# A change to a kernel

A Trainium2 kernel in raw Bass. Each change is traced through the code before it is run; then its result is given, and at the end why.

## The inputs

From the reference program:

~~~python
D_MODEL = 1024
BATCH = 1
SEQ = 256
DEPTH = 2
CHUNK = 64
GDN_HEADS = 8
GDN_DK = 128
GDN_DV = 128
GDN_CONV = 4
GDN_QK = GDN_HEADS * GDN_DK
GDN_V = GDN_HEADS * GDN_DV
GDN_IN = 2 * GDN_QK + 2 * GDN_V + 2 * GDN_HEADS
GDN_DT_MIN = 1e-3
GDN_DT_MAX = 1e-1
S5_GROUP = 16
S5_GROUPS = D_MODEL // S5_GROUP
S5_STATE = 64
S5_DT_MIN = 1e-3
S5_DT_MAX = 1e-1
D_FF = 11 * D_MODEL // 4
N_EXPERTS = 8
TOP_K = 2
D_FF_EXPERT = D_FF // 2
N_EVEN = (DEPTH + 1) // 2
N_ODD = DEPTH // 2
ALPHA = (2 * DEPTH) ** 0.25
BETA_INIT = (8 * DEPTH) ** -0.25
LN_EPS = 1e-5
NORM_EPS = 1e-6
DEPTH_2 = 1
PLE_DIM = 256
CONV_WIDTH = D_MODEL // 2
CONV_HEADS = 8
CONV_K = 3
SGU_WIDTH = D_MODEL // 2
SGU_HEADS = 8
SGU_HEAD_DIM = SGU_WIDTH // SGU_HEADS
CHUNK_2 = 128
MIX_WIDTH = CONV_WIDTH + SGU_WIDTH
IN_PROJ_WIDTH = 3 * CONV_WIDTH + 2 * SGU_WIDTH
N_GROUPS = 4
EXPERTS_PER_GROUP = 8
TOP_K_INNER = 2
D_EXPERT = D_MODEL // 2
EPS = 1e-6
_drawn_inputs = setup_inputs
def setup_inputs(seed=0):
    out = dict(first_inputs(seed))
    for name, value in second_inputs(seed + 1).items():
        if name != "x":
            out[name + "_2"] = value
    return out
def setup_inputs(seed=0):
    import zlib
    import numpy as np
    out = dict(_drawn_inputs(seed))
    spreads = {}
    factors = {'gdn_norm_g': 2.873,
     's5_lam_re': 8.0,
     's5_b_re': 3.083,
     's5_c_re': 3.142,
     'moe_b_router': 8.0,
     'g_sgu_2': 3.185,
     'b_group_2': 6.615,
     'b_router_2': 3.582,
     'g_ple_2': 7.891}
    for name, (base, spread) in spreads.items():
        noise = np.random.default_rng([zlib.crc32(name.encode()), seed]).standard_normal(out[name].shape)
        drawn = base * np.exp(spread * noise) if base else spread * noise
        out[name] = jnp.asarray(drawn.astype(out[name].dtype))
    for name, factor in factors.items():
        out[name] = (out[name] * factor).astype(out[name].dtype)
    return out
~~~

## The kernel

This version passes the check below. Parts that the changes do not touch are left out, as marked.

~~~python
from contextlib import ExitStack
from typing import NamedTuple
import numpy as np
import concourse.bass as bass
from concourse import mybir
F32 = mybir.dt.float32
F32R = mybir.dt.float32r
I32 = mybir.dt.int32
U32 = mybir.dt.uint32
ALU = mybir.AluOpType
ACT = mybir.ActivationFunctionType
AX = mybir.AxisListType
P = 128
SEQ, D = 256, 1024
HALVES, DC = SEQ // P, D // P
# ... lines 16 to 21 stand in the diff
NSTEP = SEQ // STEP
FF_E = 1408
# ... lines 24 to 27 left out
PACK, SLOTS2, FF2 = 2, 64, 512
PACKS = EXPERTS2 // PACK
CONV2_TAPS, CW, SGU_HEADS = 3, 512, 8
ALPHA = 4.0 ** 0.25
LN_EPS, NORM_EPS = 1e-5, 1e-6
UNIT = 4096
RING = 3
NEG = -1e30
U_QKV, U_Z, U_WOUT, U_FFN, U_S5IN, U_GLU, U_MOE1, U_WIN2, U_WOUT2, U_MOE2, U_PLE = (
    0, 6, 8, 10, 28, 30, 34, 106, 111, 113, 113)
DENSE_AT = {U_QKV: 0, U_Z: 6, U_WOUT: 8, U_S5IN: 10, U_GLU: 12, U_WIN2: 16, U_WOUT2: 21, U_PLE: 22}
UP_K, DOWN_C = UNIT // (PACK * 2 * FF2), UNIT // (PACK * D)
UP_UNITS, DOWN_UNITS = DC // UP_K, FF2 // P // DOWN_C
UNITS_EXPERT, UNITS_PACK = 9, UP_UNITS + DOWN_UNITS
class Chain:
    def __init__(self, sem):
        self.sem, self.n = sem, 0
    def __call__(self, eng, ins):
        self.n += 1
        ins.then_inc(self.sem, 1)
        eng.wait_ge(self.sem, self.n)
def program(nc, I, out, upto="all"):
    ctx = ExitStack()
    with ctx:
# ... lines 52 to 54 left out
        def sem(name):
            if name not in sems:
                sems[name] = ctx.enter_context(nc.semaphore(name))
            return sems[name]
        xres = sb("xres", [P, HALVES, D])
# ... lines 60 to 67 left out
        bank = [psum[:, i, :] for i in range(8)]
# ... lines 69 to 84 left out
        stats = cs(HALVES, 2, 6)
        mv = cs(HALVES, 2)
        rstd = cs(HALVES, 1)
        rtmp = cs(HALVES, 1)
# ... lines 89 to 98 left out
        g_cols = cs(3, DC)
# ... lines 100 to 106 left out
        WORK, FFN_R_AT, K0_AT, SPLIT_AT, SPLIT = 30400, 17408, 8192, 9664, 4 * D + 4 * UNIT
        GX_AT = QKV * (2 * SEQ + TAPS - 1) + 2 * D
        GW_AT = GX_AT + 5 * 2 * D
        with nc.sbuf_tensor("sb_ring", [P, RING, UNIT], F32) as ring, \
                nc.sbuf_tensor("sb_xT", [P, DC, SEQ], F32) as xT, \
                nc.sbuf_tensor("sb_lnp", [P, 2, D], F32) as lnp, \
                nc.sbuf_tensor("sb_work", [P, WORK], F32) as work:
            pass
        ring_r = sb("ring_r", [P, RING, UNIT], F32R)
        xT_r = sb("xT_r", [P, DC, SEQ], F32R)
        lnp_r = sb("lnp_r", [P, 2, D], F32R)
        with nc.sbuf_tensor("sb_below_k0", [P, K0_AT], F32), \
                nc.sbuf_tensor("sb_k0_r", [P, D], F32R) as k0_r, \
                nc.sbuf_tensor("sb_below_ffn", [P, FFN_R_AT - K0_AT - D], F32), \
                nc.sbuf_tensor("sb_ffn_r", [P, 3 * D + 2 * SEQ], F32R) as ffn_r:
            pass
        with nc.sbuf_tensor("sb_below_gx", [P, GX_AT], F32), \
                nc.sbuf_tensor("sb_gx_r", [P, 4 * D], F32R) as gx_r, \
                nc.sbuf_tensor("sb_below_gw", [P, GW_AT - GX_AT - 4 * D], F32), \
                nc.sbuf_tensor("sb_gw_r", [P, 3, D], F32R) as gw_r:
            pass
        def rounded(name, at, *shape):
            with ExitStack() as below:
                if at > 0:
                    below.enter_context(nc.sbuf_tensor("sb_below_" + name, [P, at], F32))
                return below.enter_context(nc.sbuf_tensor("sb_" + name, [P, *shape], F32R))
        S5_TMP, X2_AT, EXTRA_AT = 21664, 3 * D, 17920
        glu_high = rounded("glu_high", 0, 3, D)
        hid_low = rounded("hid_low", FFN_R_AT + DC * SEQ, DC, SEQ)
        s5_x_low = hid_low
        mix_high = rounded("mix_high", 0, 3, D)
# ... lines 138 to 143 stand in the diff
        OUT_AT = TURNED_AT + 4 * P
        XN_AT = OUT_AT + D + HALVES * D
        sel_pair = rounded("sel_pair", SEL_AT, HALVES, 2 * P)
# ... lines 147 to 153 left out
        with nc.sbuf_tensor("sb_spare", [P, UNIT], F32) as spare:
            pass
        s5_in_high = sb("s5_in_high", [P, 4, D], F32R)
        def bc(ap, axis, n):
            a = ap.unsqueeze(axis)
            shape = list(a.shape)
            shape[axis] = n
            return a.to_broadcast(shape)
        def slot(u):
            return ring[:, u % RING, :]
        def unit_ready(pe, u):
            pe.wait_ge(sem(f"unit_loaded{u % RING}"), 16 * (u // RING + 1))
        x1_high = xT_r.rearrange("p k t -> p (k t)").rearrange("p (h d) -> p h d", h=HALVES)
        x1_low = s5_in_high[:, 0:HALVES, :]
        x6_high, x6_low = x1_high, lnp_r
        OUT_HIGH = (out_even[:, 0, :], out_odd[:, :])
# ... lines 170 to 176 stand in the diff
            eng.wait_ge(sem("phase_done"), 4 * n)
        def mm(o, lhsT, rhs, start=True, stop=True, **kw):
            return nc.tensor.matmul(o, lhsT, rhs, start=start, stop=stop, **kw)
        TSTAGE = {0: 0, 1: 1, 2: 2, 4: 3, 5: 4, 6: 5}
        D_S5IN, D_GLU, D_WIN2, D_WOUT2, D_PLE, D_END = 0, 8, 24, 44, 52, 60
# ... lines 182 to 202 left out
        def dn_high(act, p):
            unit_ready(act, dn_place(p)[0])
            if p >= 3:
                act.wait_ge(sem("dense_used"), p - 2)
            act.activation(dn_buffer(p), dn_piece(ring, p), ACT.Copy).then_inc(sem("dense_high"), 1)
        def dn_low(v, p):
            v.wait_ge(sem("dense_high"), p + 1)
            v.tensor_tensor(dn_piece(ring_r, p), dn_piece(ring, p), dn_buffer(p).bitcast(F32), ALU.subtract)\
             .then_inc(sem("dense_low"), 1)
        def dn_columns_tensor(pe, p, o, xh, xlo):
            pe.wait_ge(sem("dense_low"), p + 1)
# ... lines 214 to 219 left out
        def dn_rows_tensor(pe, p, o, xh, xlo):
            pe.wait_ge(sem("dense_low"), p + 1)
            i = dn_place(p)[1]
            wh_, wl_ = dn_buffer(p), dn_piece(ring_r, p)
            for h in range(HALVES):
                t = slice(h * P, (h + 1) * P)
                for k in range(2):
                    kk = 2 * i + k
                    mm(o[h], xh[:, kk, t], wh_[:, k, :], kk == 0, False)
                    mm(o[h], xlo[:, kk, t], wh_[:, k, :], False, False)
                    ins = mm(o[h], xh[:, kk, t], wl_[:, k, :], False, kk == DC - 1)
            ins.then_inc(sem("dense_used"), 1)
# ... lines 232 to 246 stand in the diff
                if h == 0:
# ... lines 248 to 252 left out
                for f in quarters:
                    v.scalar_tensor_tensor(xn[:, h, f], xn[:, h, f], rstd[:, h, :], lnp[:, 1, f], ALU.mult, ALU.add)\
                     .then_inc(sem("rows_normed"), 1)
                return
            v.wait_ge(sem("rstd_ready"), 2 * n + h + 1)
            if n < 7:
                v.tensor_scalar(xn[:, h, :], y[:, h, :], rstd[:, h, :], None, ALU.mult).then_inc(sem("rows_normed"), 2)
            else:
                v.scalar_tensor_tensor(xn[:, h, :], y[:, h, :], rstd[:, h, :], lnp[:, 0, :], ALU.mult, ALU.mult)\
                 .then_inc(sem("rows_normed"), 2)
# ... lines 263 to 269 stand in the diff
        def norm_root(act, n, h):
            act.wait_ge(sem("var_inv"), 2 * n + h + 1)
            act.activation(rstd[:, h, :], rtmp[:, h, :], ACT.Sqrt).then_inc(sem("rstd_ready"), 1)
        def turn_bank(n, h, q):
# ... lines 274 to 280 stand in the diff
                ins.then_inc(sem("turned"), 1)
        def turn_tensor(pe, n, xn):
            t = TSTAGE[n]
            for h in range(HALVES):
                if n > 0 or h > 0:
                    turn_half(pe, n, xn, h)
            pe.wait_ge(sem("xT_ready"), 4 * (t + 1))
            if n in (0, 1):
                pe.wait_ge(sem("xl_ready"), 4 * (n + 1))
        def turn_evacuate(eng, n, gain, dst=None):
            for h in range(HALVES):
                turn_half_evacuate(eng, n, gain, dst, h)
# ... lines 293 to 295 left out
                eng.wait_ge(sem("turned"), 4 * t + 2 * h + q + 1)
# ... lines 297 to 302 left out
                ins.then_inc(sem("xT_ready"), 1)
# ... lines 304 to 315 left out
        c2 = Carver(work, 0, QKV * (SEQ + TAPS - 1))
# ... lines 317 to 823 left out
                    v.wait_ge(sem("xT_ready"), 2 * h + q + 1)
# ... lines 825 to 996 left out
                    v.wait_ge(sem("xT_ready"), 4 + 2 * h + q + 1)
# ... lines 998 to 1337 left out
        e_hidT = ew(4, P)
        assert ew.at == OUT_AT
        e_out = ew(D)
        yacc = ew(HALVES, D)
        assert ew.at == XN_AT
        xn = ew(HALVES, D)
# ... lines 1344 to 1371 left out
                pe.wait_ge(sem("xT_ready"), 4 * t + 2 * h + 2)
# ... lines 1373 to 1407 left out
        def combine_bank(i):
            return bank[6 + i if i < 2 else 2 + i][:, :]
        iota_over = ew(P)
        gate_slot = ew(2)
        moe_end = ew.at
# ... lines 1413 to 1594 left out
        def moe1_scalar(act):
# ... lines 1596 to 1603 left out
            def outputs(e):
                act.wait_ge(ped, M1_PE[e - 1, "d2b"])
                for i in range(2):
                    act.activation(OUT_HIGH[(e - 1) % 2][:, 512 * i:512 * i + 512], bank[4 + i][:, :], ACT.Copy,
                                   scale=gate_slot[:, (e - 1) % 2:(e - 1) % 2 + 1]).then_inc(step, 1)
# ... lines 1609 to 1616 left out
            def turned(e, b):
# ... lines 1618 to 1669 left out
        def moe1_vector(v):
# ... lines 1671 to 1684 left out
            step, ped, actd = sem("m1_dve"), sem("m1_pe"), sem("m1_act")
# ... lines 1686 to 1716 left out
            def turned(e, b):
# ... lines 1718 to 1771 left out
        def combine_add(v, i):
            y = yacc[:, i // 2, 512 * (i % 2):512 * (i % 2) + 512]
            return v.tensor_tensor(y, y, combine_bank(i), ALU.add)
        def residual_vector(v, n, alpha):
            for h in range(HALVES):
                for j in range(2):
                    f = slice(512 * j, 512 * j + 512)
                    ins = v.scalar_tensor_tensor(xres[:, h, f], xres[:, h, f], alpha, yacc[:, h, f], ALU.mult, ALU.add)
                    norm_stats(v, n, xres, h, j, ins)
        HOMES2 = UNITS_PACK + 3
# ... lines 1782 to 1788 stand in the diff
                return work[:, EXTRA_AT + UNIT * i:EXTRA_AT + UNIT * (i + 1)]
            if i == 3:
# ... lines 1791 to 1804 stand in the diff
            even, more = g % 2 == 0, g % 2 == 1 and g < LAST_PACK
# ... lines 1806 to 1811 left out
        def m2_dve_names(g):
            more = g % 2 == 1 and g < LAST_PACK
# ... lines 1814 to 1820 stand in the diff
            for g in range(-1, PACKS + 1):
# ... lines 1822 to 1825 left out
        M2_PE, M2_ACT, M2_DVE = m2_counts(m2_pe_names), m2_counts(m2_act_names), m2_counts(m2_dve_names)
# ... lines 1827 to 1829 left out
        def moe2_tensor(pe):
            rank_tensor(pe, 1, mask2, EXPERTS2)
            step, actd, dved = sem("m2_pe"), sem("m2_act"), sem("m2_dve")
            def dispatch(i, first=False):
                o = packs_bank(i, first)
                for c in range(2):
                    d = slice((2 * i + c) * P, (2 * i + c + 1) * P)
                    for h in range(HALVES):
                        mm(o[:, 2 * P * c:2 * P * (c + 1)], x6_high[:, h, d], sel_pair[:, h, :], h == 0, False)
# ... lines 1839 to 1845 stand in the diff
                    mm(combine_bank(i), t, out_even[:, 1, d], False, True).then_inc(step, 1)
            def unit(g, j):
                n = UNITS_PACK * g + j
                pe.wait_ge(sem(f"m2_loaded{n % HOMES2}"), 16 * (n // HOMES2 + 1))
                return home2(n)
            def up(g, k):
                w = unit(g, k // UP_K).rearrange("p (e w k n) -> p e w k n", e=PACK, w=2, k=UP_K)
                for i in range(2):
                    for e in range(PACK):
                        r = slice(SLOTS2 * e, SLOTS2 * (e + 1))
# ... lines 1856 to 1861 stand in the diff
                dispatch(i, True)
            for g in range(PACKS):
                even, more = g % 2 == 0, g % 2 == 1 and g < LAST_PACK
                if even:
                    pe.wait_ge(actd, M2_ACT[g - 1, "xh3"])
                if g > 0:
                    pe.wait_ge(dved, M2_DVE[g - 1, "h"])
# ... lines 1869 to 1894 left out
                if more:
                    pe.wait_ge(dved, M2_DVE[g, "s1"])
# ... lines 1897 to 1901 left out
                pe.wait_ge(dved, M2_DVE[g, "h"])
                for c in range(4):
# ... lines 1904 to 1909 stand in the diff
                        for e in range(PACK):
# ... lines 1911 to 1918 stand in the diff
            for h in range(HALVES):
                act.activation(gexp[:, h, :], lg[:, h, 0:GROUPS2], ACT.Exp, bias=gw[:, h, 4:5]).then_inc(sem("group_exp"), 1)
            top2_scalar(act, 1)
            step, ped, dved = sem("m2_act"), sem("m2_pe"), sem("m2_dve")
            def gathered(g, i):
                act.wait_ge(ped, M2_PE[g, f"x{i}"])
                for c in range(2):
                    q = 2 * i + c
                    ins = act.activation(xe_packs[q // 4][:, q % 4, :], packs_bank(i, g < 0)[:, 2 * P * c:2 * P * (c + 1)], ACT.Copy,
# ... lines 1928 to 1936 stand in the diff
                gathered(-1, i)
            for g in range(PACKS):
                even, more = g % 2 == 0, g % 2 == 1 and g < LAST_PACK
                if g > 0:
                    outputs(g)
                act.wait_ge(ped, M2_PE[g, f"k{DC - 1}"])
                if g > 0:
                    act.wait_ge(dved, M2_DVE[g - 1, "h"])
# ... lines 1945 to 1954 left out
        def moe2_vector(v):
# ... lines 1956 to 1981 left out
            step, ped, actd = sem("m2_dve"), sem("m2_pe"), sem("m2_act")
# ... lines 1983 to 1988 left out
            def outputs(g):
                for i in range(2):
                    d = slice(512 * i, 512 * i + 512)
                    v.wait_ge(actd, M2_ACT[g, f"y{i}"])
# ... lines 1993 to 2005 stand in the diff
            dve_link(v, v.reciprocal(gw[:, :, 5:6], gw[:, :, 5:6]))
# ... lines 2007 to 2015 left out
            for g in range(PACKS):
# ... lines 2017 to 2020 left out
                if more:
                    v.wait_ge(ped, M2_PE[g - 1, "gs"])
                    selected(g // 2 + 1)
                v.wait_ge(actd, M2_ACT[g, "s"])
# ... lines 2025 to 2037 stand in the diff
            eng.wait_ge(sem("flag_ready"), n + 1)
            return eng.value_load(smalli[0:1, n:n + 1], min_val=0, max_val=1)
        def over_wait(eng, n, it, s):
            eng.wait_ge(sem(f"over_step{n}"), it * over_steps(n) + (1 + s))
        def overflow_sync(sp, n):
            with sp.If(over_flag(sp, n) == 1):
                loaded = sem(f"over_loaded{n}")
                if n == 0:
                    with sp.Fori(0, EXPERTS) as it:
                        for b in range(len(FF_BLOCKS)):
                            over_wait(sp, n, it, 3 + 6 * b if b > 0 else 1)
                            for i in range(3):
                                if b < 2:
                                    sp.dma_start(ring[:, i, :], I["moe1_wide"][it, ((0, 1, 4), (2, 3, 5))[b][i]]).then_inc(loaded, 16)
                                else:
                                    sp.dma_start(ring[:, i, 0:3 * D], I["moe1_last"][it, i]).then_inc(loaded, 16)
                else:
                    with sp.Fori(0, PACKS) as g:
                        for e in range(PACK):
                            over_wait(sp, n, g * PACK + e, 1)
                            for i in range(2):
                                sp.dma_start(ring[:, i, :].rearrange("p (u r) -> p u r", u=UP_UNITS),
                                             I["moe2_up"][g].rearrange("u d (e w r) -> d e w u r", e=PACK, w=2)[:, e, i])\
                                    .then_inc(loaded, 16)
                            sp.dma_start(ring[:, 2, :].rearrange("p (u r) -> p u r", u=DOWN_UNITS),
# ... lines 2063 to 2072 stand in the diff
                        for h in range(HALVES):
                            for part in x:
# ... lines 2075 to 2079 left out
                    for b, nch in enumerate(OVER_BLOCKS[n]):
                        over_wait(pe, n, it, 3 + 6 * b)
# ... lines 2082 to 2092 left out
                        over_wait(pe, n, it, 8 + 6 * b)
# ... lines 2094 to 2098 left out
                        ins.then_inc(step, 1)
                    over_wait(pe, n, it, 4 + 6 * nb)
# ... lines 2101 to 2106 stand in the diff
            with act.If(over_flag(act, n) == 1):
                with act.Fori(0, OVER_EXPERTS[n]) as it:
                    over_wait(act, n, it, 2)
                    for c in range(DC):
                        src = bank[7 - c // 4][:, (c % 4) * P:(c % 4 + 1) * P]
                        if n == 0:
                            act.activation(xeT[:, c, :], src, ACT.Copy)
                        else:
                            act.activation(xeT[:, c, :], src, ACT.Copy, scale=g_cols[:, 1, c:c + 1])
                    act.activation(selT, bank[3][:, 0:SEQ], ACT.Copy).then_inc(step, 1)
                    for b, nch in enumerate(OVER_BLOCKS[n]):
                        over_wait(act, n, it, 4 + 6 * b)
                        act.activation(e_silu[0][:, 0:nch * P], bank[0][:, 0:nch * P], ACT.Silu).then_inc(step, 1)
                    over_wait(act, n, it, 3 + 6 * nb)
# ... lines 2121 to 2131 stand in the diff
                    for h in range(HALVES):
                        v.tensor_scalar(sel[:, h, :], iota_over, rank[:, h, it].unsqueeze(1), None, ALU.is_equal)
# ... lines 2134 to 2137 left out
                    for b, nch in enumerate(OVER_BLOCKS[n]):
                        over_wait(v, n, it, 5 + 6 * b)
                        v.tensor_tensor(e_hid[:, 0:nch * P], e_silu[0][:, 0:nch * P], bank[1][:, 0:nch * P], ALU.mult)\
                         .then_inc(step, 1)
                        over_wait(v, n, it, 7 + 6 * b)
# ... lines 2143 to 2152 stand in the diff
        cT = mw(NC2, SEQ)
        ycT = mw(NC2, SEQ)
# ... lines 2155 to 2158 left out
        g_sgu = mw(CW)
        vst = mw(HALVES, 6)
# ... lines 2161 to 2167 stand in the diff
        ple_g = ug.rearrange("p a b -> p (a b)")[:, 0:512]
        ple_t = vg.rearrange("p a b -> p (a b)")[:, 0:512]
        def x2_round(act, n):
            t = TSTAGE[n]
            for h in range(HALVES):
                for q in range(2):
                    o = (slice(None), slice(4 * q, 4 * q + 4), slice(h * P, (h + 1) * P))
                    act.wait_ge(sem("xT_ready"), 4 * t + 2 * h + q + 1)
                    act.activation(xT_r[o], x2_whole[o], ACT.Copy).then_inc(sem("x_rounded"), 1)
        def x2_split(v, n):
            m = 0 if n == 4 else 1
            for h in range(HALVES):
                for q in range(2):
                    o = (slice(None), slice(4 * q, 4 * q + 4), slice(h * P, (h + 1) * P))
                    v.wait_ge(sem("x_rounded"), 10 * m + 2 * h + q + 1)
                    v.tensor_tensor(x2_low[o], x2_whole[o], xT_r[o].bitcast(F32), ALU.subtract).then_inc(sem("x_split"), 1)
        def mix2_tensor(pe):
            pe.wait_ge(sem("x_split"), 4)
# ... lines 2186 to 2203 left out
            for p, (j, i) in enumerate(WOUT2_ORDER):
                if p == 4:
                    for h in range(HALVES):
                        pe.wait_ge(sem("ysgu_done"), h + 1)
                        for c in range(NC2):
                            ins = pe.transpose(bank[h][:, c * P:(c + 1) * P], vg[:, h, c * P:(c + 1) * P], ident)
                        ins.then_inc(sem("ys_ps"), 1)
                    pe.wait_ge(sem("x_split"), 8 + HALVES)
# ... lines 2212 to 2218 stand in the diff
                act.dma_start(dst, I[name]).then_inc(sem("mix2_loaded"), 16)
        def mix2_scalar(act):
            mix2_loads(act)
            for c in range(NC2):
                dn_high(act, D_WIN2 + 3 + c)
                act.wait_ge(sem("dense_used"), D_WIN2 + 2 * (c // 2) + 2)
                act.activation(cT[:, c, :], bank[c // 2][:, SEQ * (c % 2):SEQ * (c % 2) + SEQ], ACT.Copy).then_inc(sem("c_done"), 1)
# ... lines 2226 to 2229 left out
                act.activation(y2_high[:, c, :], ycT[:, c, :], ACT.Copy).then_inc(sem("x_rounded"), 1)
# ... lines 2231 to 2243 left out
            for p in range(D_WOUT2 + 2, D_WOUT2 + 6):
                dn_high(act, p)
            for h in range(HALVES):
                act.wait_ge(sem("ys_ps"), h + 1)
# ... lines 2248 to 2254 stand in the diff
            v.memset(zT[:, :, 0:CONV2_TAPS - 1], 0.0)
            v.tensor_tensor(wsT[:, :, :], wsT[:, :, :], bc(upto_t, 1, SGU_HEADS), ALU.mult).then_inc(sem("ws_masked"), 1)
            for p in range(D_WIN2 + 3, D_WIN2 + 8):
                dn_low(v, p)
            for c in range(NC2):
                dn_low(v, D_WIN2 + 8 + c)
                v.wait_ge(sem("dense_used"), D_WIN2 + NC2 + 2 * (c // 2) + 2)
# ... lines 2262 to 2276 left out
                v.wait_ge(sem("x_rounded"), 4 + c + 1)
                v.tensor_tensor(y2_low[:, c, :], ycT[:, c, :], y2_high[:, c, :].bitcast(F32), ALU.subtract).then_inc(sem("x_split"), 1)
# ... lines 2279 to 2298 left out
            for h in range(HALVES):
                v.wait_ge(sem("x_rounded"), 8 + h + 1)
                v.tensor_tensor(y2_low[:, NC2:, h * P:(h + 1) * P], bank3(h), y2_high[:, NC2:, h * P:(h + 1) * P].bitcast(F32),
                                ALU.subtract).then_inc(sem("x_split"), 1)
            for p in range(D_WOUT2 + 6, D_PLE):
                dn_low(v, p)
            for j in range(2):
                for h in range(HALVES):
                    v.wait_ge(sem("dense_used"), D_WOUT2 + 6 + 2 * j)
                    xs = xres[:, h, 512 * j:512 * j + 512]
                    ins = v.tensor_tensor(xs, xs, bank[4 + 2 * j + h][:, :], ALU.add)
                    norm_stats(v, 5, xres, h, j, ins)
# ... lines 2311 to 2349 stand in the diff
                norm_stats(v, 7, xres, h, j, v.tensor_tensor(xs, xs, ple_t, ALU.add))
            v.wait_ge(sem("lnp_loaded"), 32 * 4 + 16)
            norm_vector(v, 7, xres, xn)
        LAST = {"gdn": 1, "ffn": 2, "s5": 3, "moe1": 4, "mix2": 5, "moe2": 6, "all": 7}[upto]
# ... lines 2354 to 2356 left out
        def _(sp):
            sp.dma_start(xT[:, :, :], I["x_cols"]).then_inc(sem("first_loaded"), 16)
            def load(u, src, n=UNIT):
                sp.dma_start(slot(u)[:, 0:n], src).then_inc(sem(f"unit_loaded{u % RING}"), 16)
            def dense(u, first):
                load(u, I["w_dense"][DENSE_AT[first] + u - first])
# ... lines 2363 to 2434 left out
            def unit_read(n):
                g, j = divmod(n, UNITS_PACK)
                sp.wait_ge(sem("m2_pe"), M2_PE[g, M2_UNIT_STEP[j]])
            def pack_load(n):
                g, j = divmod(n, UNITS_PACK)
                src = I["moe2_up"][g, j] if j < UP_UNITS else I["moe2_down"][g, j - UP_UNITS]
                sp.dma_start(home2(n), src).then_inc(sem(f"m2_loaded{n % HOMES2}"), 16)
            if LAST >= 5:
                dense_phase(U_WIN2, 5)
                dense_phase(U_WOUT2, 2)
                sp.wait_ge(sem("phase_done"), 4 * 4)
# ... lines 2446 to 2474 stand in the diff
        def _(pe):
            gdn_tensor(pe)
            turn_tensor(pe, 0, xres)
# ... lines 2478 to 2487 left out
            if LAST >= 4:
                moe1_tensor(pe)
                overflow_tensor(pe, 0)
                turn_tensor(pe, 4, xn)
                phase_end(pe, 4)
            if LAST >= 5:
# ... lines 2494 to 2506 stand in the diff
        def _(act):
            gdn_scalar(act)
            phase_end(act, 1)
# ... lines 2510 to 2515 left out
            if LAST >= 4:
# ... lines 2517 to 2524 left out
                phase_end(act, 4)
            if LAST >= 5:
                mix2_scalar(act)
# ... lines 2528 to 2542 stand in the diff
        def _(v):
            gdn_vector(v)
            phase_end(v, 1)
# ... lines 2546 to 2551 left out
            if LAST >= 4:
# ... lines 2553 to 2556 left out
                for h in range(HALVES):
                    norm_stats(v, 4, xres, h, 0, v.drain())
                    norm_stats(v, 4, xres, h, 1, v.drain())
# ... lines 2560 to 2565 left out
                phase_end(v, 4)
            if LAST >= 5:
# ... lines 2568 to 2583 stand in the diff
        def _(g):
            gdn_gpsimd(g)
            phase_end(g, 1)
            if LAST >= 2:
                ffn_gpsimd(g)
# ... lines 2589 to 2596 stand in the diff
    arrays = layouts(inputs)
    nc = _bacc.Bacc("TRN2", target_bir_lowering=False, num_devices=1, dynamic_dma_scratch_size=512)
    I = {name: nc.dram_tensor(name, a.shape, F32, kind="ExternalInput").ap() for name, a in arrays.items()}
# ... lines 2600 to 2620 left out
def layouts(inp):
# ... lines 2622 to 2674 left out
    units = [by_piece(u) for u in cols(w_in, 0, 6)] + cols(w_in, 6 * 512, 2) + cols(inp["gdn_w_out"][0], 0, 2) + cols(inp["s5_w_in"][0], 0, 2)
# ... lines 2676 to 2702 left out
~~~

## The check

Each version is built for the chip and then run in the instruction-level simulator with its race detector on. The run must end, and the outputs must be finite and agree with the reference within bounds. A version can fail by a data race, a semaphore race, a deadlock, NaN or inf, wrong values, a read of memory that it has not written, or a refusal by the build. The simulator fills memory that was never written with NaN and refuses most reads of bytes that still belong to an earlier tile. The race detector takes semaphore waits and drains, with what follows from them, as order. Queue order serves between TensorE's matmuls and transposes, except in the row-tile case below; on another engine it does not order a compute instruction's write after an earlier compute instruction's read, whatever the distance. It also counts as data races, when nothing orders them, two engines on one PSUM bank and 32-partition quadrant, reads included; two matmuls from different row tiles of one tiling mode into one bank and quadrant; and two Pool instructions in which different Q7 cores both read or both write the same 16 partitions, the cores being counted from each operand's start partition. A wait on an engine's compute instruction covers its earlier compute instructions. Most reads of SBUF or PSUM bytes last written under another tensor's name are refused, padding included.

## Change 1, to the kernel above

~~~diff
--- before.py
+++ after.py
@@ -16,6 +16,7 @@
 HEADS, CHUNK = 8, 64
 QKV = 3 * HEADS
 TAPS = 4
+ROWS_WRITTEN = (0, 1, 2, 3, 4, 5, 7)
 S5_GROUPS, S5_STATE, S5_CH = 64, 64, 16
 PAIRS = S5_GROUPS // 2
 STEP = 2
@@ -138,6 +139,7 @@
         x2_low = rounded("x2_low", X2_AT, DC, SEQ)
         y2_low = rounded("y2_low", X2_AT + DC * SEQ, DC, SEQ)
         ple_high = rounded("ple_high", EXTRA_AT, 3, D)
+        ple_low = rounded("ple_low", 0, DC, SEQ)
         y2_high = rounded("y2_high", X2_AT + 2 * DC * SEQ, DC, SEQ)
         SEL_AT = DC * P
         TURNED_AT = SEL_AT + 2 * HALVES * P + SEQ + 3 * 512
@@ -170,7 +172,6 @@
         OUT_LOW = (out_even[:, 1, :], s5_in_high[:, 2, :])
         act_link = Chain(sem("act_link"))
         dve_link = Chain(sem("dve_link"))
-        pool_link = Chain(sem("pool_link"))
         NLOADS = 10
         def phase_end(eng, n):
             eng.drain().then_inc(sem("phase_done"), 1)
@@ -232,15 +233,21 @@
         def norm_stats(v, n, y, h, j, ins):
             dve_link(v, ins)
             ins = v.bn_stats(stats[:, h, j, :], y[:, h, 512 * j:512 * j + 512])
-            if j == 0:
-                return
+            if j == 1:
+                row_moments(v, n, h, ins)
+        def row_sums(v, n, y, h):
+            for j in range(2):
+                ins = v.bn_stats(stats[:, h, j, :], y[:, h, 512 * j:512 * j + 512])
+            row_moments(v, n, h, ins)
+        def row_moments(v, n, h, ins):
             dve_link(v, ins)
             dve_link(v, v.bn_aggr(mv[:, h, :], stats[:, h, :, :].rearrange("p a b -> p (a b)")))
-            eps = LN_EPS if n < 4 else NORM_EPS
             if n >= 4:
                 dve_link(v, v.scalar_tensor_tensor(mv[:, h, 1:2], mv[:, h, 0:1], mv[:, h, 0:1], mv[:, h, 1:2], ALU.mult, ALU.add))
-            dve_link(v, v.tensor_scalar(rtmp[:, h, :], mv[:, h, 1:2], eps, None, ALU.add))
+            dve_link(v, v.tensor_scalar(rtmp[:, h, :], mv[:, h, 1:2], LN_EPS if n < 4 else NORM_EPS, None, ALU.add))
             v.reciprocal(rtmp[:, h, :], rtmp[:, h, :]).then_inc(sem("var_inv"), 1)
+        def rows_at(n):
+            return 4 * ROWS_WRITTEN.index(n)
         def norm_half(v, n, y, xn, h):
             if n < 4:
                 quarters = (slice(0, 512), slice(512, 1024))
@@ -263,7 +270,7 @@
         def norm_vector(v, n, y, xn):
             for h in range(HALVES):
                 norm_half(v, n, y, xn, h)
-            v.wait_ge(sem("rows_normed"), 4 * n + 4)
+            v.wait_ge(sem("rows_normed"), rows_at(n) + 4)
         def norm_scalar(act, n):
             for h in range(HALVES):
                 norm_root(act, n, h)
@@ -274,7 +281,8 @@
             return bank[2 * h + q if n == 0 else 4 + 2 * h + q]
         def turn_half(pe, n, xn, h):
             for q in range(2):
-                pe.wait_ge(sem("rows_normed"), 4 * n + 2 * h + (q + 1 if n < 4 else 2))
+                rows = max(m for m in ROWS_WRITTEN if m <= n)
+                pe.wait_ge(sem("rows_normed"), rows_at(rows) + 2 * h + (q + 1 if rows < 4 else 2))
                 for c in range(4):
                     ins = pe.transpose(turn_bank(n, h, q)[:, c * P:(c + 1) * P],
                                        xn[:, h, (4 * q + c) * P:(4 * q + c + 1) * P], ident)
@@ -1782,7 +1790,7 @@
         UNITS2 = PACKS * UNITS_PACK
         LAST_PACK = PACKS - 1
         M2_UNIT_STEP = [f"k{UP_K * i + UP_K - 1}" for i in range(UP_UNITS)] + [f"d{DOWN_C * i + DOWN_C - 1}" for i in range(DOWN_UNITS)]
-        M2_RING = {4: U_MOE2 - 3, 5: U_MOE2 - 2, 6: U_MOE2 - 1}
+        M2_RING = {6: U_MOE2 - 3, 7: U_MOE2 - 2, 8: U_MOE2 - 1}
         def home2(n):
             i = n % HOMES2
             if i < 3:
@@ -1791,14 +1799,14 @@
                 return spare[:, :]
             if i in M2_RING:
                 return slot(M2_RING[i])
-            return work[:, SPLIT_AT + UNIT * (i - 7):SPLIT_AT + UNIT * (i - 6)]
+            return work[:, SPLIT_AT + UNIT * (i - 4):SPLIT_AT + UNIT * (i - 3)]
         assert SPLIT_AT + 2 * UNIT <= EXTRA_AT and EXTRA_AT + 3 * UNIT <= WORK
         def m2_pe_names(g):
             even, more = g % 2 == 0, g % 2 == 1 and g < LAST_PACK
             if g < 0:
                 return ["x0", "x1", "x2", "x3"]
             if g == PACKS:
-                return ["c0", "c1", "c2", "c3"]
+                return ["c0", "c2", "c1", "c3"]
             return (["k0", "k1"] + (["c0", "c1", "c2", "c3"] if g > 0 else []) + [f"k{i}" for i in range(2, DC)]
                     + (["st", "gs"] if even else []) + (["x0", "x1", "x2", "x3"] if more else []) + ["t", "d0", "d1", "d2", "d3"])
         def m2_act_names(g):
@@ -1814,7 +1822,7 @@
             if g < 0:
                 return ["s0", "s1"]
             if g == PACKS:
-                return ["ol0", "ol1", "c0", "c1", "c2", "c3"]
+                return ["ol0", "ol1", "c0", "c2", "c1", "c3"]
             return ((["ol0", "ol1", "c0", "c1", "c2", "c3"] if g > 0 else []) + (["s0", "s1"] if more else []) + ["h", "t"])
         def m2_counts(names_of):
             table, n = {}, 0
@@ -1839,7 +1847,9 @@
                         ins = mm(o[:, 2 * P * c:2 * P * (c + 1)], x6_low[:, h, d], sel_pair[:, h, :], False, h == HALVES - 1)
                 ins.then_inc(step, 1)
             def combine(g):
-                for i in range(4):
+                for i in range(4) if g < LAST_PACK else (0, 2, 1, 3):
+                    if g == LAST_PACK:
+                        pe.wait_ge(dved, M2_DVE[PACKS, f"ol{i % 2}"])
                     t = selT_packs[:, g % 2, P * (i // 2):P * (i // 2) + P]
                     d = slice(512 * (i % 2), 512 * (i % 2) + 512)
                     mm(combine_bank(i), t, out_even[:, 0, d], True, False)
@@ -1856,6 +1866,16 @@
                         x = xe_packs[k // 4][:, k % 4, P * (g % 2) + SLOTS2 * e:P * (g % 2) + SLOTS2 * (e + 1)]
                         ins = mm(bank[i][r, :], x, w[:, e, i, k % UP_K, :], k == 0, k == DC - 1)
                 ins.then_inc(step, 1)
+            def down_last():
+                units = [unit(LAST_PACK, UP_UNITS + j).rearrange("p (e c n) -> p e c n", e=PACK, c=DOWN_C) for j in range(DOWN_UNITS)]
+                for n in range(2):
+                    for c in range(4):
+                        for e in range(PACK):
+                            r = slice(SLOTS2 * e, SLOTS2 * (e + 1))
+                            ins = mm(bank[4 + n][r, :], e_hidT[:, c, r], units[c // DOWN_C][:, e, c % DOWN_C, 512 * n:512 * n + 512],
+                                     c == 0, c == 3)
+                        if c % 2 == 1:
+                            ins.then_inc(step, 1)
             pe.wait_ge(dved, M2_DVE[-1, "s1"])
             pe.wait_ge(sem("rows_split"), 2)
             for i in range(4):
@@ -1904,6 +1924,9 @@
                     ins = pe.transpose(bank[2][:, c * P:(c + 1) * P], e_hid[:, c * P:(c + 1) * P], ident)
                 ins.then_inc(step, 1)
                 pe.wait_ge(dved, M2_DVE[g, "t"])
+                if g == LAST_PACK:
+                    down_last()
+                    continue
                 for c in range(4):
                     w = unit(g, UP_UNITS + c // DOWN_C).rearrange("p (e c n) -> p e c n", e=PACK, c=DOWN_C)
                     for n in range(2):
@@ -1911,8 +1934,9 @@
                             r = slice(SLOTS2 * e, SLOTS2 * (e + 1))
                             ins = mm(bank[4 + n][r, :], e_hidT[:, c, r], w[:, e, c % DOWN_C, 512 * n:512 * n + 512], c == 0, c == 3)
                     ins.then_inc(step, 1)
-            pe.wait_ge(dved, M2_DVE[PACKS, "ol1"])
+            flag = over_flag(pe, 1)
             combine(LAST_PACK)
+            return flag
         def moe2_scalar(act):
             act.activation(x6_high[:, :, :], xn[:, :, :], ACT.Copy).then_inc(sem("rows_high"), 1)
             act.wait_ge(sem("group_max"), 1)
@@ -1928,9 +1952,12 @@
                                          scale=g_cols[:, 1, q:q + 1])
                 ins.then_inc(step, 1)
             def outputs(g):
-                act.wait_ge(ped, M2_PE[g - 1, "d3"])
+                if g < PACKS:
+                    act.wait_ge(ped, M2_PE[g - 1, "d3"])
                 act.wait_ge(step, M2_ACT[(g - 1) // 2 * 2, "gs"])
                 for i in range(2):
+                    if g == PACKS:
+                        act.wait_ge(ped, M2_PE[LAST_PACK, ("d1", "d3")[i]])
                     act.activation(out_even[:, 0, 512 * i:512 * i + 512], bank[4 + i][:, :], ACT.Copy,
                                    scale=gate_slot[:, (g - 1) % 2:(g - 1) % 2 + 1]).then_inc(step, 1)
             for i in range(4):
@@ -1993,13 +2020,10 @@
                     v.scalar_tensor_tensor(out_even[:, 1, d], bank[4 + i][:, :], gate_slot[:, (g - 1) % 2:(g - 1) % 2 + 1],
                                            out_even[:, 0, d].bitcast(F32), ALU.mult, ALU.subtract).then_inc(step, 1)
             def combined(g):
-                for i in range(4):
+                for i in range(4) if g < PACKS else (0, 2, 1, 3):
                     v.wait_ge(ped, M2_PE[g, f"c{i}"])
-                    if g == 1:
-                        y = yacc[:, i // 2, 512 * (i % 2):512 * (i % 2) + 512]
-                        v.tensor_copy(y, combine_bank(i)).then_inc(step, 1)
-                    else:
-                        combine_add(v, i).then_inc(step, 1)
+                    xs = xres[:, i // 2, 512 * (i % 2):512 * (i % 2) + 512]
+                    v.tensor_tensor(xs, xs, combine_bank(i), ALU.add).then_inc(step, 1)
             selected(0)
             v.wait_ge(sem("group_exp"), 2)
             dve_link(v, v.tensor_reduce(gw[:, :, 5], gexp[:, :, :], AX.X, ALU.add))
@@ -2025,13 +2049,16 @@
                 v.tensor_tensor(e_hid, e_silu[0], bank[1][:, :], ALU.mult).then_inc(step, 1)
                 v.wait_ge(ped, M2_PE[g, "t"])
                 v.tensor_copy(e_hidT[:, :, :], bank3(2)).then_inc(step, 1)
+            flag = over_flag(v, 1)
             outputs(PACKS)
             combined(PACKS)
             v.wait_ge(step, M2_DVE[PACKS, "c3"])
+            return flag
         OVER_EXPERTS = (EXPERTS, EXPERTS2, EXPERTS2)
         OVER_BLOCKS = (FF_BLOCKS, (FF2 // P,), (FF2 // P,))
         OVER_FIRST = (SLOTS1, SLOTS2, SLOTS2 + P)
         OVER_X = ((xres,), (x6_high.bitcast(F32), x6_low.bitcast(F32)), (x6_high.bitcast(F32), x6_low.bitcast(F32)))
+        OVER_SUM = (yacc, xres, xres)
         def over_steps(n):
             return 6 * len(OVER_BLOCKS[n]) + 6
         def over_flag(eng, n):
@@ -2063,10 +2090,12 @@
                                          I["moe2_down"][g].rearrange("u f (e r) -> f e u r", e=PACK)[:, e])\
                                 .then_inc(loaded, 16)
                 over_wait(sp, n, OVER_EXPERTS[n], 0)
-        def overflow_tensor(pe, n):
+                if n == 1:
+                    overflow_sync(sp, 2)
+        def overflow_tensor(pe, n, flag=None):
             nb, x = len(OVER_BLOCKS[n]), OVER_X[n]
             step = sem(f"over_step{n}")
-            with pe.If(over_flag(pe, n) == 1):
+            with pe.If((over_flag(pe, n) if flag is None else flag) == 1):
                 with pe.Fori(0, OVER_EXPERTS[n]) as it:
                     over_wait(pe, n, it, 1)
                     for c in range(DC):
@@ -2101,6 +2130,9 @@
                     for i in range(4):
                         ins = mm(bank[i][:, :], selT[:, P * (i // 2):P * (i // 2) + P], e_out[:, 512 * (i % 2):512 * (i % 2) + 512])
                     ins.then_inc(step, 1)
+                over_wait(pe, n, OVER_EXPERTS[n], 0)
+                if n == 1:
+                    overflow_tensor(pe, 2)
         def overflow_scalar(act, n):
             nb = len(OVER_BLOCKS[n])
             step = sem(f"over_step{n}")
@@ -2121,11 +2153,14 @@
                     for i in range(2):
                         ins = act.activation(e_out[:, 512 * i:512 * i + 512], bank[4 + i][:, :], ACT.Copy)
                     ins.then_inc(step, 1)
-        def overflow_vector(v, n):
+                over_wait(act, n, OVER_EXPERTS[n], 0)
+                if n == 1:
+                    overflow_scalar(act, 2)
+        def overflow_vector(v, n, flag=None):
             nb = len(OVER_BLOCKS[n])
             step = sem(f"over_step{n}")
             rank, gate = ((mask1, comb1), (mask2, comb2), (mask2, comb2))[n]
-            with v.If(over_flag(v, n) == 1):
+            with v.If((over_flag(v, n) if flag is None else flag) == 1):
                 v.tensor_scalar(iota_over, iota, float(OVER_FIRST[n] + 1), None, ALU.add).then_inc(step, 1)
                 with v.Fori(0, OVER_EXPERTS[n]) as it:
                     over_wait(v, n, it, 0)
@@ -2143,10 +2178,12 @@
                         v.tensor_copy(e_hidT[:, 0:nch, :], bank3(2)[:, 0:nch, :]).then_inc(step, 1)
                     over_wait(v, n, it, 5 + 6 * nb)
                     for i in range(4):
-                        y = yacc[:, i // 2, 512 * (i % 2):512 * (i % 2) + 512]
+                        y = OVER_SUM[n][:, i // 2, 512 * (i % 2):512 * (i % 2) + 512]
                         ins = v.tensor_tensor(y, y, bank[i][:, :], ALU.add)
                     ins.then_inc(step, 1)
                 over_wait(v, n, OVER_EXPERTS[n], 0)
+                if n == 1:
+                    overflow_vector(v, 2)
         mw = Carver(work, moe_end, WORK)
         NC2 = CW // P
         zT = mw(NC2, SEQ + CONV2_TAPS - 1)
@@ -2161,7 +2198,11 @@
         vmv = mw(HALVES, 2)
         vrs = mw(HALVES, 1)
         SD = CW // SGU_HEADS
-        pT = lnp[:, 1, 0:2 * SEQ].rearrange("p (k t) -> p k t", k=2)
+        assert moe_end + 2 * D + 2 * SEQ <= moe_end + NC2 * (3 * SEQ + CONV2_TAPS - 1)
+        w_ple = work[:, moe_end:moe_end + 2 * D].rearrange("p (k n) -> p k n", k=2)
+        pT = work[:, moe_end + 2 * D:moe_end + 2 * D + 2 * SEQ].rearrange("p (k t) -> p k t", k=2)
+        emb = yacc
+        ple_whole = work[:, 0:DC * SEQ].rearrange("p (k t) -> p k t", k=DC)
         x2_whole = work[:, X2_AT:X2_AT + DC * SEQ].rearrange("p (k t) -> p k t", k=DC)
         assert X2_AT + 3 * DC * SEQ <= moe_end and s5_tmp_at == S5_TMP, (moe_end, s5_tmp_at)
         assert mw.at <= EXTRA_AT, mw.at
@@ -2212,7 +2253,13 @@
                 elif i < 2:
                     pe.wait_ge(sem("x_split"), 4 + 2 * i + 2)
                 dn_rows_tensor(pe, D_WOUT2 + p, (bank[4 + 2 * j][:, :], bank[5 + 2 * j][:, :]), y2_high, y2_low)
-            turn_tensor(pe, 5, xn)
+            emb_tensor(pe, 0, 0)
+            emb_tensor(pe, 0, 1)
+            turn_half(pe, 5, xn, 0)
+            emb_tensor(pe, 1, 0)
+            turn_half(pe, 5, xn, 1)
+            emb_tensor(pe, 1, 1)
+            pe.wait_ge(sem("side_kept"), 4)
             logits_tensor(pe, 5)
         def mix2_loads(act):
             for name, dst in (("wsT", wsT), ("g_sgu", g_sgu)):
@@ -2248,7 +2295,10 @@
                 act.activation(y2_high[:, NC2:, h * P:(h + 1) * P], bank3(h), ACT.Copy).then_inc(sem("x_rounded"), 1)
             for p in range(D_WOUT2 + 6, D_PLE):
                 dn_high(act, p)
-            norm_scalar(act, 5)
+            norm_root(act, 5, 0)
+            emb_scalar(act, 0)
+            norm_root(act, 5, 1)
+            emb_scalar(act, 1)
             logits_scalar(act, 5)
         def mix2_vector(v):
             v.wait_ge(sem("mix2_loaded"), 32)
@@ -2311,39 +2361,69 @@
             norm_vector(v, 5, xres, xn)
             turn_evacuate(v, 5, g_cols[:, 1, :])
         def late_loads(act):
-            act.dma_start(pT, I["pT"]).then_inc(sem("p_loaded"), 16)
             act.dma_start(lnp[:, 0, :], I["g_final"]).then_inc(sem("lnp_loaded"), 16)
-        def emb_tensor(pe):
-            pe.wait_ge(sem("p_loaded"), 16)
-            unit_ready(pe, U_PLE)
-            w = slot(U_PLE)[:, 0:2 * D].rearrange("p (k n) -> p k n", k=2)
-            for j in range(2):
-                for h in range(HALVES):
-                    for k in range(2):
-                        ins = mm(bank[2 * j + h][:, :], pT[:, k, h * P:(h + 1) * P], w[:, k, 512 * j:512 * j + 512], k == 0, k == 1)
-                    ins.then_inc(sem("ple_ps"), 1)
+        def emb_tensor(pe, j, h):
+            pe.wait_ge(sem("p_loaded"), 32)
+            for k in range(2):
+                ins = mm(bank[2 * j + h][:, :], pT[:, k, h * P:(h + 1) * P], w_ple[:, k, 512 * j:512 * j + 512], k == 0, k == 1)
+            ins.then_inc(sem("side_ps"), 1)
+        def emb_scalar(act, j):
+            for h in range(HALVES):
+                act.wait_ge(sem("side_ps"), 2 * j + h + 1)
+                act.activation(emb[:, h, 512 * j:512 * j + 512], bank[2 * j + h][:, :], ACT.Copy).then_inc(sem("side_kept"), 1)
+        QUARTERS = (0, 2, 1, 3)
+        def quarter(t, i):
+            return t[:, 4 * (i % 2):4 * (i % 2) + 4, P * (i // 2):P * (i // 2) + P]
+        def sums_tensor(pe):
+            for i in QUARTERS:
+                pe.wait_ge(sem("m2_dve"), M2_DVE[PACKS, f"c{i}"])
+                for c in range(4):
+                    ins = pe.transpose(combine_bank(i)[:, c * P:(c + 1) * P],
+                                       xres[:, i // 2, 512 * (i % 2) + c * P:512 * (i % 2) + (c + 1) * P], ident)
+                ins.then_inc(sem("turned"), 1)
+        def sums_evacuate(v):
+            for m, i in enumerate(QUARTERS):
+                v.wait_ge(sem("turned"), 4 * TSTAGE[6] + m + 1)
+                v.tensor_tensor(quarter(ple_whole, i), combine_bank(i).rearrange("p (c t) -> p c t", c=4),
+                                bc(g_cols[:, 2, 4 * (i % 2):4 * (i % 2) + 4], 2, P), ALU.mult).then_inc(sem("xT_ready"), 1)
+        def sums_round(act):
+            for m, i in enumerate(QUARTERS):
+                act.wait_ge(sem("xT_ready"), 4 * TSTAGE[6] + m + 1)
+                act.activation(quarter(xT_r, i), quarter(ple_whole, i), ACT.Copy).then_inc(sem("x_rounded"), 1)
+        def sums_split(v):
+            for m, i in enumerate(QUARTERS):
+                v.wait_ge(sem("x_rounded"), 10 + m + 1)
+                v.tensor_tensor(quarter(ple_low, i), quarter(ple_whole, i), quarter(xT_r, i).bitcast(F32), ALU.subtract)\
+                 .then_inc(sem("x_split"), 1)
         def ple_tensor(pe):
             pe.wait_ge(sem("x_split"), 14)
             for j in range(2):
                 for i in range(4):
-                    dn_rows_tensor(pe, D_PLE + 4 * j + i, (bank[4 + 2 * j][:, :], bank[5 + 2 * j][:, :]), xT_r, x2_low)
+                    dn_rows_tensor(pe, D_PLE + 4 * j + i, (bank[4 + 2 * j][:, :], bank[5 + 2 * j][:, :]), xT_r, ple_low)
         def ple_scalar(act):
-            for p in range(D_PLE + 3, D_END):
+            late_loads(act)
+            dn_high(act, D_PLE + 3)
+            norm_scalar(act, 6)
+            for p in range(D_PLE + 4, D_END):
                 dn_high(act, p)
             for i in range(4):
                 act.wait_ge(sem("dense_used"), D_PLE + 4 + 4 * (i // 2))
                 if i >= 1:
                     act.wait_ge(sem("ple_done"), i)
-                act.activation(ple_g, bank[4 + i][:, :], ACT.Sigmoid).then_inc(sem("ple_sig"), 1)
+                act.activation(ple_g, bank[4 + i][:, :], ACT.Sigmoid, scale=rstd[:, i % 2, :]).then_inc(sem("ple_sig"), 1)
             norm_scalar(act, 7)
         def ple_vector(v):
+            v.wait_ge(sem("dense_low"), D_PLE + 2)
+            dn_low(v, D_PLE + 2)
+            for h in range(HALVES):
+                row_sums(v, 6, xres, h)
             for p in range(D_PLE + 3, D_END):
                 dn_low(v, p)
-            v.wait_ge(sem("ple_ps"), 4)
+            v.wait_ge(sem("side_kept"), 4)
             for i in range(4):
                 j, h = i // 2, i % 2
                 v.wait_ge(sem("ple_sig"), i + 1)
-                ins = v.tensor_tensor(ple_t, ple_g, bank[i][:, :], ALU.mult)
+                ins = v.tensor_tensor(ple_t, ple_g, emb[:, h, 512 * j:512 * j + 512], ALU.mult)
                 ins.then_inc(sem("ple_done"), 1)
                 v.wait_ge(sem("ple_done"), i + 1)
                 xs = xres[:, h, 512 * j:512 * j + 512]
@@ -2446,29 +2526,28 @@
                 for n in range(4):
                     pack_load(n)
             if LAST >= 6:
-                for n in range(4, 7):
+                sp.wait_ge(sem("x_split"), 4 + NC2)
+                sp.dma_start(w_ple, I["w_ple"].rearrange("p (k n) -> p k n", k=2)).then_inc(sem("p_loaded"), 16)
+                sp.dma_start(pT, I["pT"]).then_inc(sem("p_loaded"), 16)
+                for n in M2_RING:
                     released(M2_RING[n])
                     pack_load(n)
                 sp.wait_ge(sem("phase_done"), 4 * 5)
-                for n in range(7, HOMES2):
+                for n in (4, 5):
                     pack_load(n)
                 for n in range(HOMES2, UNITS2):
                     unit_read(n - HOMES2)
                     pack_load(n)
-                for n in (1, 2):
-                    overflow_sync(sp, n)
+                overflow_sync(sp, 1)
             if LAST >= 7:
-                for u in (U_PLE + 2, U_PLE, U_PLE + 1):
+                for u in (U_PLE + 1, U_PLE + 2):
                     home = [i for i in M2_RING if M2_RING[i] % RING == u % RING][0]
                     unit_read(max(n for n in range(UNITS2) if n % HOMES2 == home))
-                    if u == U_PLE:
-                        load(u, I["w_ple"], 2 * D)
-                    else:
-                        dense(u, U_PLE)
+                    dense(u, U_PLE)
             nst = {1: 0, 2: 1, 3: 2, 4: 4, 5: 5, 6: 6, 7: 7}[LAST]
             src = xn if LAST == 7 else xres
             for h in range(HALVES):
-                sp.wait_ge(sem("rows_normed"), 4 * nst + 2 * h + 2)
+                sp.wait_ge(sem("rows_normed"), rows_at(nst) + 2 * h + 2)
                 sp.dma_start(out[h], src[:, h, :]).then_inc(sem("stored"), 16)
             sp.wait_ge(sem("stored"), 16 * STORES)
         @block.tensor
@@ -2494,13 +2573,8 @@
                 mix2_tensor(pe)
                 phase_end(pe, 5)
             if LAST >= 6:
-                moe2_tensor(pe)
-                for n in (1, 2):
-                    overflow_tensor(pe, n)
-                if LAST >= 7:
-                    emb_tensor(pe)
-                turn_tensor(pe, 6, xn)
-                phase_end(pe, 6)
+                overflow_tensor(pe, 1, moe2_tensor(pe))
+                sums_tensor(pe)
             if LAST >= 7:
                 ple_tensor(pe)
         @block.scalar
@@ -2528,15 +2602,11 @@
                 phase_end(act, 5)
             if LAST >= 6:
                 moe2_scalar(act)
-                for n in (1, 2):
-                    overflow_scalar(act, n)
-                if LAST >= 7:
-                    late_loads(act)
-                for p in range(D_PLE, D_PLE + 3):
+                overflow_scalar(act, 1)
+                for p in range(D_PLE, D_PLE + 2):
                     dn_high(act, p)
-                norm_scalar(act, 6)
-                x2_round(act, 6)
-                phase_end(act, 6)
+                sums_round(act)
+                dn_high(act, D_PLE + 2)
             if LAST >= 7:
                 ple_scalar(act)
         @block.vector
@@ -2568,16 +2638,9 @@
                 mix2_vector(v)
                 phase_end(v, 5)
             if LAST >= 6:
-                moe2_vector(v)
-                for n in (1, 2):
-                    overflow_vector(v, n)
-                residual_vector(v, 6, 1.0)
-                norm_vector(v, 6, xres, xn)
-                for p in range(D_PLE, D_PLE + 3):
-                    dn_low(v, p)
-                turn_evacuate(v, 6, g_cols[:, 2, :], x2_whole)
-                x2_split(v, 6)
-                phase_end(v, 6)
+                overflow_vector(v, 1, moe2_vector(v))
+                sums_evacuate(v)
+                sums_split(v)
             if LAST >= 7:
                 ple_vector(v)
         @block.gpsimd
@@ -2589,8 +2652,11 @@
                 phase_end(g, 2)
             if LAST >= 3:
                 phase_end(g, 3)
-            for n in range(4, min(LAST, 6) + 1):
+            for n in range(4, min(LAST, 5) + 1):
                 phase_end(g, n)
+            if LAST >= 6:
+                for p in range(D_PLE, D_PLE + 2):
+                    dn_low(g, p)
 def kernel(**inputs):
     import concourse.bacc as _bacc
     from concourse.bass_utils import run_bass_kernel_spmd as _run
~~~

### Trace

1. Hunks in order.
- `ROWS_WRITTEN`, `rows_at`: new thresholds on `rows_normed`.
- `ple_low`: a float32r name on work columns 0 to 2047. `pool_link` goes.
- `row_moments` is taken out of `norm_stats`, and `row_sums` is new.
- `turn_half` and `norm_vector` use `rows_at`.
- Homes 4 to 8 are renumbered: ring homes become 6, 7, 8 and work homes 4, 5.
- The last pack runs `down_last`; its combine order is 0, 2, 1, 3.
- `outputs(PACKS)` waits per half; `combined` adds into `xres`.
- Overflow 2 nests in overflow 1, flags are read early, and sums go to `OVER_SUM`.
- `w_ple`, `pT` and `emb` get new places; the embedding matmul moves to `mix2`.
- `sums_*` replaces residual, normalisation and turn 6; the sigmoid takes `scale=rstd`.
- Unit 113 is no longer loaded, phase 6 is gone, and GpSimd runs two `dn_low`.

2. Rows. `rows_at(n)` is 4n for n up to 5, and `rows_at(7)` is 24. Stages 0 to 5 leave 24 and stage 6 no longer increments, so `rows_at(7) + 4` = 28 is reached exactly. `var_inv` still gets 13 and 14 from `row_moments`, so stage 7 keeps 15 and 16. These counts agree.

3. Homes. UP_K = 2, UP_UNITS = 4, DOWN_UNITS = 2, UNITS_PACK = 6 and HOMES2 = 9; with 16 packs there are 96 units. Homes 4 and 5 are work 9664 to 17855, and 6, 7, 8 are ring slots 2, 0, 1. Units 6, 7, 8 follow `released`; units 4 and 5 follow `phase_done` 20. Units 114 and 115 take slots 0 and 1, homes 7 and 8, whose last users are units 88 and 89, both in pack 14 and covered by `unit_read`. `unit_ready` asks 16 * 39 for both, and the loads on each semaphore number 39 without unit 113. The dense index stays 23 and 24.

4. Is the early `w_ple` load a race? With `pT` it covers `moe_end` to `moe_end + 2559`, which is `zT`, `cT` and 504 columns of `ycT` (1032 + 1024 + 1024 columns). Sync waits `x_split` 4 + NC2 = 8, the fourth `y2_low` subtract. That follows ScalarE's `y2_high` read through `x_rounded`, and VectorE's earlier instructions are covered. The convolution body is left out, but GpSimd does nothing in that phase. Home 4 overlaps these bytes and is loaded only after phase 5, behind the embedding matmuls.

5. Embedding banks 0 to 3. Banks 0 and 1 held the `ys` transposes; `pe.wait_ge(sem("x_split"), 8 + HALVES)` precedes their reuse and VectorE's subtract follows ScalarE's copy. Banks 2 and 3 are written after `turn_half(pe, 5, xn, 0)`, whose `rows_normed` wait follows both other engines' earlier work. Circularity: ScalarE does root 0, copies j = 0, root 1, copies j = 1. TensorE does bank 0, bank 1, half 0, bank 2, half 1, bank 3. Half 1 needs root 1, which needs only the first two banks, so there is no cycle. `side_kept` 4 precedes the logits. The dropped `xT_ready` wait of `turn_tensor` is replaced by the per-half wait printed at `4 * t + 2 * h + 2`.

6. Does `emb` survive? TURNED_AT = 3328, OUT_AT = 3840, so `yacc` is 4864 to 6911. That overlaps `x2_low` and `y2_low` (5120 to 7167). ScalarE writes it after `norm_root(act, 5, 0)`; that `var_inv` follows VectorE's wait for `dense_used` D_WOUT2 + 8, all readers done. In pack work `yacc` was an accumulator from pack 1, so per-pack buffers cannot lie there. `OVER_SUM` and `combined` now send that sum to `xres`. Scratch used only before pack 1 is in left-out lines.

7. Last pack. `down_last` runs n = 0 with c = 0..3, stepping d0, d1, then n = 1 with d2, d3. ScalarE reads bank 4 after d1 while TensorE writes bank 5, which are different banks. VectorE's `ol0` and `ol1` follow `y0` and `y1`. `combine` i = 0 writes bank 6 and i = 2 bank 4, both after `ol0`; i = 1 and 3 write banks 7 and 5 after `ol1`. The name lists carry c0, c2, c1, c3 on both engines. Each `xres` add waits on a combine that follows VectorE's previous pack, as `ol` comes after the earlier adds.

8. Overflow. More than 192 rows implies more than 64, so nesting flag 2 loses nothing. TensorE and ScalarE now wait `over_wait(..., OVER_EXPERTS[n], 0)`, the value VectorE's last increment gives (32 * 12 + 1). That keeps `sums_tensor` from reading `xres` before its last overflow add. The early flag reads have their own `flag_ready` wait.

9. `sums_*`. Quarter i is transposed into `combine_bank(i)` after its own add, so the bank's reader is done. `turned` 21 to 24, `xT_ready` 21 to 24, `x_rounded` 11 to 14 and `x_split` 11 to 14 continue counts 20, 20, 10 and 10. `quarter` and the `xres` slice agree on half i // 2 and columns 512 * (i % 2). `ple_whole` and `ple_low` share bytes: the split reads work's bytes and writes under the new name in place, after ScalarE's `x_rounded` for that quarter. The later matmul reads `ple_low`, written whole by four quarters. Overwriting columns 0 to 2047 and `xT_r` follows `turned`; the PSUM page of the Trainium skill says matmuls complete in program order, so earlier dispatch reads are finished.

10. Dense pieces 52 to 59. ScalarE writes `ple_high` at 17920, home 0, last used by unit 90 in pack 15; ScalarE has waited d3. GpSimd takes `dense_low` to 53 and 54 after `dense_high` 53 and 54; VectorE waits 54 before adding 55. Only one engine can meet each threshold. GpSimd's operands are `ring`, `ring_r` and `ple_high`, all SBUF, which the GPSIMD page permits for elementwise work; both instructions start at the same partitions, so the cores do not cross. ScalarE's piece 55 waits `dense_used` 53, which needs only piece 52 and `x_split` 14, so there is no deadlock.

11. Does the sigmoid read `rstd` too early, being written on ScalarE itself? The roots precede piece 56. `dn_high(act, 59)` waits `dense_used` 57, which needs `dense_low` 57, hence `dense_high` 57, incremented after the roots. That closes the read. Root 7 rewrites `rstd` after `var_inv`, which follows every `ple_sig`. Values: a row factor commutes with the product, so sigmoid(rstd * (x g) W) equals the old form.

12. `late_loads` writes `lnp[:, 0, :]`, where `x6_low` was. ScalarE has then seen `xT_ready` 24, which follows every TensorE read of it. Removing `phase_end(…, 6)` leaves no printed wait on 24 counts. Whether a left-out line uses `pool_link` or the `side_*` names is not visible.

13. Weighing: no printed line leads to a failure. The riskiest access is `emb`, parked in `yacc` throughout the packs, closed by the move of all sums to `xres`; next is `rstd` in the sigmoid, closed by `dense_used` 57. The forecast is a pass, with residual doubt over left-out scratch and names.

Verdict before the run: it passes the check (chance of passing: 77 in 100).

### Result

The version passed the check. It also gave the right result on a Trainium2 chip.

## Why change 1 passed

A near version failed with a semaphore race:

~~~text
SemaphoreRace: PE (I-9866) waits for semaphore $186 dense_low >= 53, which can be met by Pool (I-15148) (incremented it to 53) and also by DVE (I-15053) (incremented it to 55): on hardware the wait may pass after either.
~~~

From that version to this one:

~~~diff
--- before.py
+++ after.py
@@ -173,5 +173,4 @@
         act_link = Chain(sem("act_link"))
         dve_link = Chain(sem("dve_link"))
-        pool_link = Chain(sem("pool_link"))
         NLOADS = 10
         def phase_end(eng, n):
@@ -2261,5 +2260,5 @@
             turn_half(pe, 5, xn, 1)
             emb_tensor(pe, 1, 1)
-            pe.wait_ge(sem("emb_done"), 4)
+            pe.wait_ge(sem("side_kept"), 4)
             logits_tensor(pe, 5)
         def mix2_loads(act):
@@ -2368,9 +2367,9 @@
             for k in range(2):
                 ins = mm(bank[2 * j + h][:, :], pT[:, k, h * P:(h + 1) * P], w_ple[:, k, 512 * j:512 * j + 512], k == 0, k == 1)
-            ins.then_inc(sem("ple_ps"), 1)
+            ins.then_inc(sem("side_ps"), 1)
         def emb_scalar(act, j):
             for h in range(HALVES):
-                act.wait_ge(sem("ple_ps"), 2 * j + h + 1)
-                act.activation(emb[:, h, 512 * j:512 * j + 512], bank[2 * j + h][:, :], ACT.Copy).then_inc(sem("emb_done"), 1)
+                act.wait_ge(sem("side_ps"), 2 * j + h + 1)
+                act.activation(emb[:, h, 512 * j:512 * j + 512], bank[2 * j + h][:, :], ACT.Copy).then_inc(sem("side_kept"), 1)
         QUARTERS = (0, 2, 1, 3)
         def quarter(t, i):
@@ -2415,4 +2414,5 @@
             norm_scalar(act, 7)
         def ple_vector(v):
+            v.wait_ge(sem("dense_low"), D_PLE + 2)
             dn_low(v, D_PLE + 2)
             for h in range(HALVES):
@@ -2420,5 +2420,5 @@
             for p in range(D_PLE + 3, D_END):
                 dn_low(v, p)
-            v.wait_ge(sem("emb_done"), 4)
+            v.wait_ge(sem("side_kept"), 4)
             for i in range(4):
                 j, h = i // 2, i % 2
~~~

The easiest place to break is `dense_low`, which two engines now increment for neighbouring pieces. D_PLE is 52. GpSimd's `for p in range(D_PLE, D_PLE + 2)` runs `dn_low` for pieces 52 and 53, raising the count to 53 and 54. VectorE then does piece 54. TensorE takes the count as proof that a given piece is split: for piece 52 it waits `dense_low` at 53.

Inside `dn_low`, VectorE waits only `dense_high` at 55. ScalarE raises that after `dense_used` 52, which does not need either of GpSimd's subtractions. So without a further wait VectorE's increment could stand in for GpSimd's, and TensorE could read `ring_r` before piece 52 was split.

The near version lacked `v.wait_ge(sem("dense_low"), D_PLE + 2)`. Its message names this case: PE waiting for 53, met by Pool I-15148 (to 53) or DVE I-15053 (to 55). The added line holds VectorE until 54, so both Pool increments precede its own. It cannot lock up: those two need only `dense_high` 53 and 54 from ScalarE.

The message supplies the case, a wait that an increment it did not count can also meet, which is a race when that increment is ordered neither after the wait nor after the increments that the wait counted; the code supplies the counts. This version ran clean in the simulator and gave the right result on the chip; the near version on a chip is not run.

The trace in hindsight. Step 10 decided it: "VectorE waits 54 before adding 55" is the line whose absence the near version's message reports. The closing step ranked `emb` and `rstd` as the riskiest accesses instead, but the reason needed was already on the page.

The counts recomputed agree: homes 6 to 8 on slots 2, 0, 1; units 88 and 89 in pack 14; 39 loads on each of slots 0 and 1; `yacc` at 4864 to 6911; `over_step` 385. One sentence is too broad: step 11 says `var_inv` follows every `ple_sig`, but `var_inv` 15 follows only `ple_sig` 3. That covers both sigmoids that read half 0 of `rstd`, and `var_inv` 16 follows all four, so its conclusion stands.

Step 6 rested in part on an inference about per-pack buffers, step 4 on an unseen convolution body, and step 12 left unseen names open. The pass settles those for the checked run.

To carry over. When part of a counted sequence of pieces moves to a second engine that increments the same semaphore, check that the continuing engine's increment is ordered after the other engine's increments, as by a wait for their last value, or else after each wait that it could meet, since waiting only for its own input can let its increment meet an earlier threshold.
